# A change to a kernel

A Trainium2 kernel in raw Bass. Each change is traced through the code before it is run; then its result is given, and at the end why.

## The inputs

From the reference program:

~~~python
D_MODEL = 1024
BATCH = 1
SEQ = 512
DEPTH = 2
CHUNK = 64
Q_BLOCK = 128
EPS = 1e-6
GLA_HEADS = 4
GLA_DK = 64
GLA_DV = 128
GLA_RANK = 16
GLA_TAU = 16.0
DSA_HEADS = 4
DSA_HD = 128
IDX_HEADS = 8
IDX_HD = 64
TOPK_MAX = 256
DIFF_HEADS = 4
DIFF_HD = 64
BR_W = 512
N_BRANCH = 3
SIZES = [
    GLA_HEADS * GLA_DK, GLA_HEADS * GLA_DK, GLA_HEADS * GLA_DV, GLA_RANK, BR_W,
    DSA_HEADS * DSA_HD, DSA_HEADS * DSA_HD, DSA_HEADS * DSA_HD,
    IDX_HEADS * IDX_HD, IDX_HD, IDX_HEADS, BR_W,
    DIFF_HEADS * 2 * DIFF_HD, DIFF_HEADS * 2 * DIFF_HD, DIFF_HEADS * 2 * DIFF_HD, BR_W,
    N_BRANCH * D_MODEL,
]
N_IN = int(sum(SIZES))
SPLIT_AT = [int(s) for s in np.cumsum(SIZES)[:-1]]
F32 = jnp.float32
MIX_WIDTH = D_MODEL
POOL_WIDTH = D_MODEL // 2
POOL_WINDOWS = (2, 4, 8, 16)
POOL_GROUPS = len(POOL_WINDOWS)
POOL_GC = POOL_WIDTH // POOL_GROUPS
HEAD_DIM = 64
NSA_HEADS = (MIX_WIDTH - POOL_WIDTH) // HEAD_DIM
KV_GROUPS = 2
CMP_LEN = 32
CMP_STRIDE = 16
def setup_inputs(seed=0):
    out = dict(first_inputs(seed))
    for name, value in second_inputs(seed + 1).items():
        if name != "x":
            out[name + "_2"] = value
    return out
def setup_inputs(seed=0):
    import zlib
    import numpy as np
    out = dict(_drawn_inputs(seed))
    spreads = {}
    factors = {'gla_norm_g': 5.658,
     'dsa_qn_g': 8.0,
     'dsa_kn_g': 8.0,
     'diff_qn_g': 6.488,
     'diff_kn_g': 6.386,
     'diff_lq1': 3.253,
     'diff_lk1': 4.669,
     'b_mod_2': 3.077,
     'norm1_2': 7.665,
     'q_norm_2': 8.0,
     'k_norm_2': 8.0}
    for name, (base, spread) in spreads.items():
        noise = np.random.default_rng([zlib.crc32(name.encode()), seed]).standard_normal(out[name].shape)
        drawn = base * np.exp(spread * noise) if base else spread * noise
        out[name] = __import__('jax').numpy.asarray(drawn.astype(out[name].dtype))
    for name, factor in factors.items():
        out[name] = (out[name] * factor).astype(out[name].dtype)
    return out
~~~

## The kernel

This version passes the check below. Parts that the changes do not touch are left out, as marked.

~~~python
import numpy as np
from contextlib import ExitStack
import concourse.bass as bass
from concourse import mybir
ALU = mybir.AluOpType
ACT = mybir.ActivationFunctionType
F32 = mybir.dt.float32
F32R = mybir.dt.float32r
BF16 = mybir.dt.bfloat16
I32 = mybir.dt.int32
AX = mybir.AxisListType.X
P = 128
DEPTH = 2
T = 512
TILES = T // P
D = 1024
KC = D // P
CHUNK = 64
EPS = 1e-6
NEG = -(2.0 ** 100)
TAKEN = -3.0e38
UNSEEN = -1.0e38
C_GQ, C_GK, C_GV, C_GA, C_GZ = 0, 256, 512, 1024, 1040
C_BQ, C_BK, C_BV, C_IQ, C_IK, C_IW, C_BZ = 1552, 2064, 2576, 3088, 3600, 3664, 3672
C_CQ, C_CK, C_CV, C_CZ, C_GATE = 4184, 4696, 5208, 5720, 6232
GLA_RANK, GLA_DK, GLA_TAU, IDX_HEADS, TOPK = 16, 64, 16.0, 8, 128
E_U, E_Q, E_K, E_V = 0, 512, 1024, 1408
N_V = 408
N_CMP, CMP_LEN, CMP_STRIDE = 31, 32, 16
FF_GROUPS = 8
RAW, SPLIT = 3, 5
WIDTH = [P * (t + 1) for t in range(TILES)]
AT = [sum(WIDTH[:t]) for t in range(TILES)]
SCRATCH = 4
MOD_STEPS = 96
MOD_FIRST = 122
COLS = {}
def _cols():
    n = 0
    for l in range(DEPTH):
        for name, k in (("norm_g", 8), ("dsa_q", 1), ("dsa_k", 1), ("diff_q", 1), ("diff_k", 1),
                        ("norm1", 8), ("norm2", 8), ("pool_scale", 4)):
            COLS[name, l] = n
            n += k
    COLS["c"] = n
    return n + 8
N_COLS = _cols()
def unit(name, l, block, col, n, slices, rows=D, w="w_in", row0=0, act="h"):
    quarters, chunks = (1, KC) if name == "small" else (rows // 256, 2)
    return dict(name=name, l=l, block=block, col=col, n=n, slices=slices, quarters=quarters, chunks=chunks,
                w=w, row0=row0, act=act)
def tok(n=512, c0=0):
    return [("tok", t, c0, n) for t in range(TILES)]
def feat(blocks=4, c0=0):
    return [("feat", b, c0 + b * P, P) for b in range(blocks)]
def halves():
    return [(f"feat{half}", b, b * P, P) for half in range(2) for b in range(4)]
def make_timeline(blocks=(1, 2), layers=DEPTH):
    line, units = [], []
    def sweeps(u):
        units.append(u)
        i = len(units) - 1
        return [("sweep", i, p, q) for p in range(len(u["slices"]) // 2) for q in range(u["quarters"])]
    def weave(main, fill):
        n, m, k = len(main), len(fill), 0
        for i, steps in enumerate(main):
            line.extend(steps)
            upto = (i + 1) * m // n
            line.extend(fill[k:upto])
            k = upto
    def norm_head(stage, first, then=[]):
        early = [[("stats", stage, 0)], [("stats", stage, 1)], [("turn", stage, 0)], [("turn", stage, 1)]]
        last = line[-2:] if line else []
        if last and all(x[0] == "sweep" for x in last):
            del line[-2:]
            line.extend([last[0]] + early[0] + [last[1]] + early[1] + [("stats", stage, 2)] + early[2] + early[3] + [("stats", stage, 3)])
        else:
            line.extend(early[0] + early[1] + [("columns",)] + early[2] + early[3] + [("stats", stage, 2), ("stats", stage, 3)])
            then = [("constants",)] + then
        line.extend(first[0:1] + [("turn", stage, 2)] + first[1:2] + [("turn", stage, 3)] + first[2:4] + then + first[4:])
    if 1 in blocks:
        for l in range(layers):
            U = lambda name, col, n, slices, **k: sweeps(unit(name, l, 1, col, n, slices, **k))
# ... lines 84 to 103 left out
            def branch(b):
                out = []
                for c in range(2):
                    out += U(f"gate{b}{c}", C_GATE + b * D + c * 512, 512, tok())
                    out += U(f"br{b}{c}", c * 512, 512, tok(), rows=512, w=f"w_br{b}", act="y")
                return out
# ... lines 110 to 140 left out
    if 2 in blocks:
        for l in range(layers):
            U = lambda name, col, n, slices, **k: sweeps(unit(name, l, 2, col, n, slices, **k))
# ... lines 144 to 189 left out
    if 2 in blocks:
        where = {}
        for n, step in enumerate(line):
# ... lines 193 to 198 left out
        after = {}
        one, two = where.get((1, 0), []), where.get((2, 0), [])
# ... lines 201 to 204 left out
        old, line = line, []
        for n, step in enumerate([None] + old):
            if step == ("gains", layers - 1):
                line.append(("mod_sum", layers * MOD_STEPS // 4 - 1))
            if n:
                line.append(step)
            for m in after.get(n - 1, []):
                if m % 4 == 2 and m >= 4:
                    line.append(("mod_sum", m // 4 - 1))
                line.append(("mod", m))
    late, out = [], []
    for step in line:
# ... lines 217 to 225 left out
class Ledger:
    def __init__(self, known=None):
        self.count, self.events, self.known = {}, {}, known
        self.sems, self.banks, self.last = {}, {}, {}
    def mark(self, sem, *keys, by=1):
        self.sems[sem.name] = sem
        self.count[sem.name] = self.count.get(sem.name, 0) + by
        for key in keys:
            self.note(key, sem)
        return by
    def note(self, key, sem):
        assert key not in self.events, key
        self.events[key] = (sem.name, self.count[sem.name])
    def now(self, sem):
        return self.count[sem.name]
    def at(self, *key):
        if self.known is None:
            return 1
        return self.known.events[key if len(key) > 1 else key[0]][1]
    def place(self, *key):
        if self.known is None:
            return self.any, 1
        name, value = self.known.events[key if len(key) > 1 else key[0]]
        return self.by_name[name], value
BANK_RINGS = {"proj": ((0,), (1,), (2,), (3,)), "aux": ((4,), (5,), (6,)), "out": ((7,),),
              "pair": ((0, 1), (2, 3), (4, 5)), "aux6": ((6,),)}
def build(nc, a, out, known=None, blocks=(1, 2), layers=DEPTH):
    line, units = make_timeline(blocks, layers)
# ... lines 254 to 258 left out
    G = len(stream)
    L = Ledger(known)
    bank_of = known.banks if known else L.banks
    scr_slot, scr_prev, n, holder = {}, {}, 0, {}
    for step in line:
# ... lines 264 to 276 left out
        elif step[0] in ("k_rope", "q_rope", "cmp_key", "o_turn"):
# ... lines 278 to 286 left out
    for step in line:
# ... lines 288 to 294 left out
    def y_free(step):
        _, l, m, t = step
        if m == "c":
            return [("turned", ("key_turn", l, "ck", TILES - 1))]
        prev = scr_prev["scr", step]
        return [] if prev is None else [("free", prev)]
    def y_at(l, m, t):
        return ybuf[:, t] if m == "c" else scr[:, scr_slot["scr", ("y_tok", l, m, t)]]
    with ExitStack() as ctx:
        def sb(name, shape, dt=F32):
            return ctx.enter_context(nc.sbuf_tensor(name, shape, dt))
        def semaphore(name):
            return ctx.enter_context(nc.semaphore(name))
        product, act_high, act_result = semaphore("product"), semaphore("act_high"), semaphore("act_result")
        dve_result, pool_low = semaphore("dve_result"), semaphore("pool_low")
        const_loaded, x_loaded, old_x_loaded = semaphore("const_loaded"), semaphore("x_loaded"), semaphore("old_x_loaded")
        late_loaded = semaphore("late_loaded")
        vec_loaded, cmp_loaded, rates_loaded = semaphore("vec_loaded"), semaphore("cmp_loaded"), semaphore("rates_loaded")
        mod_loaded, raw_loaded = semaphore("mod_loaded"), [semaphore(f"raw_loaded{i}") for i in range(RAW)]
        cmp_w_loaded = semaphore("cmp_w_loaded")
        x_saved, stored = semaphore("x_saved"), semaphore("stored")
        L.any = product
        L.by_name = {sem.name: sem for sem in (product, act_high, act_result, dve_result, pool_low, x_loaded, *raw_loaded)}
        mark, note, at, place, now = L.mark, L.note, L.at, L.place, L.now
# ... lines 319 to 321 left out
        raw = sb("raw", [P, RAW, 2, 512])
        wh, wl = sb("wh", [P, SPLIT, 2, 512], F32R), sb("wl", [P, SPLIT, 2, 512], F32R)
        scr = sb("scr", [P, SCRATCH, 512])
        tokr = sb("tokr", [P, 2, 512])
        modw, macc = sb("modw", [P, 2, 256]), sb("macc", [P, 2, 256])
        modT = sb("modT", [P, DEPTH, 48])
        gain = sb("gain", [P, 2, KC])
        cact = sb("cact", [P, 16])
# ... lines 330 to 333 left out
        with nc.sbuf_tensor("arena", [P, 64 * 256], F32) as arena:
# ... lines 335 to 350 left out
        ps = ctx.enter_context(nc.psum_tensor("ps", [P, 8, 512], F32))
        ident, sufm, ind, ones_col = cf[:, 0:128], cf[:, 128:256], cf[:, 256:258], cf[:, 258:259]
# ... lines 353 to 356 left out
        def region(kb, *shape, of=None):
            n = int(np.prod(shape))
            v = (arena if of is None else of)[:, kb * 256:kb * 256 + n]
            names = "abcd"[:len(shape)]
            if len(shape) > 1:
                v = v.rearrange(f"p ({' '.join(names)}) -> p {' '.join(names)}",
                                **{m: s for m, s in zip(names[1:], shape[1:])})
            return v
# ... lines 365 to 368 left out
        PR = {"b": region(48, 2, 512), "c": region(16, 4, 512)}
        PT = {"b": region(52, 2, 512), "c": region(24, 2, 512)}
# ... lines 371 to 378 left out
        S = region(40, 2, 8, 128)
        lqk = region(16, 2 * DEPTH * 2, 64)
        cb32 = region(4, 512)
        rows, rows2, rows3 = region(20, 128), region(21, 128), region(22, 128)
# ... lines 383 to 391 left out
        PP, PPT = region(16, 2, 2, 512), region(24, 2, 2, 512)
        ffacc, grow2 = region(0, TILES, D, of=arena2), region(16, D, of=arena2)
        hgain = glag[:, :, :].rearrange("p l (j n) -> p (l j) n", j=2)
        F = [(yTh, yTl), (f2h, f2l)]
        SS = {"ek": 4, "eq": 5, "bq": 0, "bk": 1, "cq": 2, "ck": 3}
        def q_scale(m, t, h, c):
            n = 4 * t + h if m == "b" else 8 * t + 2 * h + c
            return stat[:, SS[m + "q"], n:n + 1]
        def piece(buffer, slot, u):
            v = buffer[:, slot].rearrange("p c n -> p (c n)")
            return v.rearrange("p (c n) -> p c n", c=u["chunks"])[:, :, 0:u["n"]]
        def col(name, l, k=0, n=1):
            c = COLS[name, l] + k if name != "c" else COLS["c"] + k
            return colT[:, c:c + n]
        def y_parts(step):
            _, l, m, t = step
            y = y_at(l, m, t)
            if m != "a":
                return [(y, ps[:, bank_of.get(("value", l, m, t), 0)], z_[m][:, t])]
            heads = lambda v, odd: v.rearrange("p (n o d) -> p n o d", n=2, o=2)[:, :, odd]
            return [(heads(y, odd), ps[:, bank_of.get((("gla_out", l, t), odd), 0), 0:256].rearrange("p (n d) -> p n d", n=2),
                     heads(z_[m][:, t], odd)) for odd in range(2)]
# ... lines 414 to 420 left out
        def _(sp):
            def load_weights(g):
                u, q = stream[g]
                if g >= RAW:
                    sp.wait_ge(pool_low, at("low", g - RAW))
                slot = g % RAW
                src = w_src[u["w"]](u)[u["row0"] + 256 * q:u["row0"] + 256 * q + P * u["chunks"], :]
                src = src.rearrange("(c p) n -> p c n", p=P)
                if u["name"] == "small":
                    sp.dma_start(piece(raw, slot, u)[:, :, 0:16], src[:, :, C_GA:C_GA + 16]).then_inc(raw_loaded[slot], mark(raw_loaded[slot], by=16))
                    sp.dma_start(piece(raw, slot, u)[:, :, 16:88], src[:, :, C_IK:C_IK + 72])\
                        .then_inc(raw_loaded[slot], mark(raw_loaded[slot], ("raw", g), by=16))
                else:
                    sp.dma_start(raw[:, slot, :, 0:u["n"]], src[:, :, u["col"]:u["col"] + u["n"]])\
                        .then_inc(raw_loaded[slot], mark(raw_loaded[slot], ("raw", g), by=16))
            sp.dma_start(cf[:], a["cf"]).then_inc(const_loaded, mark(const_loaded, by=16))
            for t in range(TILES):
                sp.dma_start(xm[:, t], a["x"][0, t * P:(t + 1) * P, :]).then_inc(x_loaded, mark(x_loaded, by=16))
            for (name, l), r in [(k, v) for k, v in COLS.items() if isinstance(k, tuple)]:
                src = {"norm_g": "norm_g", "dsa_q": "dsa_qn_g", "dsa_k": "dsa_kn_g", "diff_q": "diff_qn_g",
                       "diff_k": "diff_kn_g", "norm1": "norm1_2", "norm2": "norm2_2",
                       "pool_scale": "pool_scale_2"}[name]
                if name.startswith("diff"):
                    for half in range(2):
                        sp.dma_start(rows[r:r + 1, half * 64:half * 64 + 64], a[src][l:l + 1, :])\
                            .then_inc(const_loaded, mark(const_loaded, by=16))
                else:
                    v = a[src][l].rearrange("(k p) -> k p", p=P)
                    sp.dma_start(rows[r:r + v.shape[0], :], v).then_inc(const_loaded, mark(const_loaded, by=16))
            r = COLS["c"]
            sp.dma_start(rows[r:r + 8, :], a["c_2"][0].rearrange("(k p) -> k p", p=P))\
                .then_inc(const_loaded, mark(const_loaded, by=16))
# ... lines 453 to 458 left out
            def load_mod(m):
                l, piece, pairs = m // MOD_STEPS, m % MOD_STEPS // 4, m % 4
                c = slice(256 * piece, 256 * piece + 256)
                if m > 0:
                    sp.wait_ge(dve_result, at("mod", m - 1))
                src = a["w_mod_2"][l, 256 * pairs:256 * pairs + 256, c].rearrange("(c p) n -> p c n", p=P)
                sp.dma_start(modw[:], src).then_inc(mod_loaded, mark(mod_loaded, ("modw", m), by=16))
            issued = min(RAW, G)
            for g in range(issued):
                load_weights(g)
            for step in line:
                if step[0] == "sweep":
                    _, i, p, q = step
                    while issued <= min(start[i] + q + SPLIT + RAW if p == len(units[i]["slices"]) // 2 - 1
                                        else start[i] + SPLIT + RAW - 1, G - 1):
                        load_weights(issued)
                        issued += 1
                elif step[0] == "stats" and step[1][0] == "n" and step[1][1] > 0:
                    l, t = step[1][1], step[2]
                    sp.wait_ge(*place("x", ("n", l), t))
                    sp.dma_start(a["x_kept"][l, t], xm[:, t]).then_inc(x_saved, mark(x_saved, ("saved", l, t), by=16))
                elif step[0] == "constants":
                    sp.dma_start(cb32, a["cb"]).then_inc(late_loaded, mark(late_loaded, by=16))
                    for l in range(DEPTH):
                        sp.dma_start(rows3[48 * l:48 * l + 48, :], a["b_mod_2"][l].rearrange("(k p) -> k p", p=P))\
                            .then_inc(late_loaded, mark(late_loaded, by=16))
                        sp.dma_start(glag[:, l], a["gla_norm_g"][l].partition_broadcast(P)).then_inc(late_loaded, mark(late_loaded, by=16))
                        for j, name in enumerate(("diff_lq1", "diff_lk1", "diff_lq2", "diff_lk2")):
                            sp.dma_start(lqk[:, 4 * l + j], a[name][l].partition_broadcast(P))\
                                .then_inc(late_loaded, mark(late_loaded, by=16))
                    for l in range(DEPTH):
                        for kv in range(2):
                            j = 16 * (2 * l + kv)
                            for hf in range(2):
                                sp.dma_start(rows2[j:j + 16, hf * 64:hf * 64 + 64],
                                             a["cmp_pe_2"][l, kv, hf * 16:hf * 16 + 16, :]).then_inc(late_loaded, mark(late_loaded, by=16))
                    note("late consts", late_loaded)
                    if 2 in blocks:
                        load_mod(0)
                elif step[0] == "vectors":
                    l = step[1]
                    if l > 0:
                        sp.wait_ge(product, at("rates", l - 1, TILES - 1))
                    sp.dma_start(wab[0:16], a["gla_wa2"][l]).then_inc(rates_loaded, mark(rates_loaded, by=16))
                    sp.dma_start(wab[16:17], a["gla_ba"][l:l + 1, :]).then_inc(rates_loaded, mark(rates_loaded, ("wab", l), by=16))
                elif step[0] == "mod":
                    if step[1] + 1 < MOD_STEPS * layers:
                        load_mod(step[1] + 1)
                elif step[0] == "layer":
# ... lines 508 to 511 left out
                    elif 1 in blocks:
                        sp.wait_ge(product, at("merged_turned", layers - 1, 0))
                    vl = lambda dst, src: sp.dma_start(dst, src).then_inc(vec_loaded, mark(vec_loaded, by=16))
                    vl(rot, a["rot"].rearrange("(t p) n -> p t n", p=P))
                    vl(hgain[:, 0], a["q_norm_2"][l].partition_broadcast(P))
                    for j in range(3):
                        vl(hgain[:, 1 + j], a["k_norm_2"][l, (1, 2, 0)[j]].partition_broadcast(P))
                    note(("rope_loaded", l), vec_loaded)
                    vl = lambda dst, src: sp.dma_start(dst, src).then_inc(cmp_w_loaded, mark(cmp_w_loaded, by=16))
                    for kv in range(2):
                        for hf in range(2):
# ... lines 523 to 526 left out
                elif step[0] == "cmp_hidden" and step[2] == 1:
                    l = step[1]
                    sp.wait_ge(dve_result, at("cX", l, 0))
                    sp.wait_ge(dve_result, at("cX", l, 1))
                    sp.dma_start(poolw, a["pool_w_2"][l].rearrange("g c d -> c g d")).then_inc(cmp_loaded, mark(cmp_loaded, ("poolw", l), by=16))
                elif step[0] == "merge_turn":
                    _, l, t = step
# ... lines 534 to 536 left out
                    else:
                        for tt in range(TILES):
                            sp.wait_ge(x_saved, at("all_saved", l))
                        src = a["x_kept"][l, t]
                    sp.dma_start(xm[:, t], src).then_inc(old_x_loaded, mark(old_x_loaded, by=16))
                    if t == TILES - 1:
                        for tt in range(TILES):
# ... lines 544 to 546 left out
            for t in range(TILES):
                sp.wait_ge(*place("x", "end", t))
                sp.dma_start(out[0, t * P:(t + 1) * P, :], xm[:, t]).then_inc(stored, mark(stored, by=16))
            sp.wait_ge(stored, now(stored))
        @block.gpsimd
        def _(pool):
            for g in range(G):
                u = stream[g][0]
                pool.wait_ge(act_high, at("high", g))
                pool.tensor_tensor(piece(wl, g % SPLIT, u), piece(raw, g % RAW, u),
                                   piece(wh, g % SPLIT, u).bitcast(F32), ALU.subtract)\
                    .then_inc(pool_low, mark(pool_low, ("low", g)))
        @block.tensor
        def _(pe):
            turn = {}
            def bank(ring, key):
                n = turn.get(ring, 0)
                turn[ring] = n + 1
                b = BANK_RINGS[ring][n % len(BANK_RINGS[ring])]
                for x in b:
                    if x in L.last:
                        pe.wait_ge(*place("free", L.last[x]))
                    L.last[x] = key
                L.banks[key] = b[0]
                return ps[:, b[0]:b[0] + 2] if len(b) == 2 else ps[:, b[0]]
            def turn4(dst, src, n=4):
                for c in range(n):
                    last = pe.transpose(dst[:, c * P:(c + 1) * P], src[:, c * P:(c + 1) * P], ident)
                return last
            def sweep(i, p, q):
                u = units[i]
                g = start[i] + q
                pair = u["slices"][2 * p:2 * p + 2]
                pe.wait_ge(pool_low, at("low", g))
                Ah, Al = (yTh, yTl) if u["act"] == "y" else (hTh, hTl)
                if u["act"] == "ff":
# ... lines 583 to 586 left out
                for k, (mode, idx, c0, n) in enumerate(pair):
# ... lines 588 to 607 left out
                    for c in range(u["chunks"]):
                        x = 2 * q + c
                        for n_pass, (A, W) in enumerate(((Ah, wh), (Ah, wl), (Al, wh))):
                            w = piece(W, g % SPLIT, u)[:, c]
# ... lines 612 to 629 left out
                    if keys:
                        last.then_inc(product, mark(product, *keys))
            pe.wait_ge(const_loaded, at("consts"))
            for step in line:
                kind = step[0]
# ... lines 635 to 640 left out
                elif kind == "constants":
                    b = bank("aux", "late cols")
                    pe.wait_ge(late_loaded, at("late consts"))
                    pe.transpose(b[:, 256:352], rows3[0:96, :], ident[0:96, 0:96])
                    pe.transpose(b[:, 128:192], rows2[0:64, :], ident[0:64, 0:64])\
# ... lines 646 to 726 left out
                elif kind == "logits":
                    _, l, m, t, h, c = step
                    W = WIDTH[t]
# ... lines 730 to 762 left out
                elif kind == "mod_sum":
                    b = bank("aux", step)
                    j = step[1]
                    pe.wait_ge(dve_result, at("mod", 4 * j + 3))
                    for c in range(2):
                        last = pe.matmul(b[:, c:c + 1], macc[:, j % 2, c * P:(c + 1) * P], ones_col, start=True, stop=True)
                    last.then_inc(product, mark(product, ("mod_sum", j)))
# ... lines 770 to 846 left out
                elif kind == "pair_logits":
                    _, l, t, h = step
                    W = WIDTH[t]
# ... lines 850 to 907 left out
        def _(act):
            def high(g):
                u = stream[g][0]
                act.wait_ge(*place("raw", g))
                if g >= SPLIT:
                    act.wait_ge(product, at("used", g - SPLIT))
                act.activation(piece(wh, g % SPLIT, u), piece(raw, g % RAW, u), ACT.Copy)\
                    .then_inc(act_high, mark(act_high, ("high", g)))
            for g in range(RAW):
                high(g)
            made = [RAW]
            def scratch(key):
                if scr_prev[key] is not None:
                    act.wait_ge(*place("free", scr_prev[key]))
                return scr[:, scr_slot[key]]
# ... lines 923 to 1002 left out
            for step in line:
# ... lines 1004 to 1013 left out
                elif kind == "constants":
                    if 2 in blocks:
                        act.wait_ge(dve_result, at("cols"))
                        act.activation(cact[:, 8:16], col("c", 0, 0, 8), ACT.Tanh, scale=0.5).then_inc(act_result, mark(act_result, "c_tanh"))
# ... lines 1018 to 1033 left out
                elif kind in ("q_turn", "key_turn"):
# ... lines 1035 to 1039 left out
                    act.wait_ge(product, at("turned", step))
                    act.wait_ge(dve_result, at("cols"))
                    act.activation(dst, ps[:, bank_of.get(step, 0)].rearrange("p (h n) -> p h n", h=4), ACT.Copy,
                                   scale=col(name, l)).then_inc(act_result, mark(act_result, (r + "T", l, m, t), ("free", step)))
                elif kind == "small_turn":
                    _, l, t = step
# ... lines 1046 to 1090 left out
                elif kind == "logits":
                    _, l, m, t, h, c = step
                    W = WIDTH[t]
# ... lines 1094 to 1209 left out
        def _(dve):
# ... lines 1211 to 1329 left out
                        dve.tensor_tensor(dst, dst, g, ALU.add).then_inc(dve_result, mark(dve_result, ("free", gate), *fin))
# ... lines 1331 to 1338 left out
            def rotate(x, tmp, table, nh, rows=P):
                for half in range(2):
                    sine = table[:, 64 + 32 * half:96 + 32 * half].unsqueeze(1).to_broadcast([rows, nh, 32])
                    dve.tensor_tensor(tmp[:, :, 32 * half:32 * half + 32], x[:, :, 32 - 32 * half:64 - 32 * half],
                                      sine, ALU.mult).then_inc(dve_result, mark(dve_result))
                    dve.wait_ge(dve_result, now(dve_result))
                dve.tensor_tensor(x, x, table[:, 0:64].unsqueeze(1).to_broadcast([rows, nh, 64]), ALU.mult)\
                    .then_inc(dve_result, mark(dve_result))
                dve.wait_ge(dve_result, now(dve_result))
            for step in line:
# ... lines 1349 to 1354 left out
                elif kind == "columns":
                    dve.wait_ge(product, at("rows_turned"))
                    dve.tensor_copy(colT[:], ps[:, bank_of.get("cols", 0), 0:N_COLS])\
                        .then_inc(dve_result, mark(dve_result, "cols", ("free", "cols")))
                    dve.wait_ge(dve_result, now(dve_result))
                elif kind == "constants":
                    dve.wait_ge(late_loaded, at("late consts"))
                    dve.tensor_copy(cb[:], cb32).then_inc(dve_result, mark(dve_result, "masks"))
                    dve.wait_ge(dve_result, now(dve_result))
# ... lines 1364 to 1376 left out
                    dve.wait_ge(product, at("late_rows_turned"))
                    dve.tensor_copy(peT[:], ps[:, bank_of.get("late cols", 0), 128:192]).then_inc(dve_result, mark(dve_result))
                    dve.wait_ge(dve_result, now(dve_result))
                    dve.tensor_copy(modT[:, :, :], ps[:, bank_of.get("late cols", 0), 256:352].rearrange("p (l k) -> p l k", l=DEPTH))\
                        .then_inc(dve_result, mark(dve_result, ("free", "late cols")))
                    dve.wait_ge(dve_result, now(dve_result))
                    if 2 in blocks:
                        dve.wait_ge(act_result, at("c_tanh"))
                        dve.scalar_tensor_tensor(cact[:, 0:8], cact[:, 8:16], 1.0, col("c", 0, 0, 8), ALU.add, ALU.mult)\
                            .then_inc(dve_result, mark(dve_result))
                        dve.wait_ge(dve_result, now(dve_result))
                        dve.tensor_scalar(cact[:, 0:8], cact[:, 0:8], 0.5, None, ALU.mult).then_inc(dve_result, mark(dve_result))
# ... lines 1389 to 1466 left out
                elif kind == "index":
                    _, l, t, h = step
                    key = ("scr", step)
                    W = WIDTH[t]
# ... lines 1471 to 1475 left out
                        dve.tensor_scalar(s, r, w, None, ALU.mult).then_inc(dve_result, mark(dve_result, ("free", key)))
# ... lines 1477 to 1587 left out
                elif kind == "prob":
                    _, l, m, t, h = step
                    W = WIDTH[t]
# ... lines 1591 to 1614 left out
                elif kind == "mod":
                    m = step[1]
                    pair, j = m % 4, m // 4
                    acc = macc[:, j % 2]
                    dve.wait_ge(mod_loaded, at("modw", m))
                    if pair == 0 and j >= 2:
                        dve.wait_ge(product, at("mod_sum", j - 2))
                    for c in range(2):
                        k = 2 * pair + c
                        if k == 0:
                            dve.tensor_scalar(acc, modw[:, c], cact[:, k:k + 1], None, ALU.mult)\
                                .then_inc(dve_result, mark(dve_result))
                            dve.wait_ge(dve_result, now(dve_result))
                        else:
                            dve.scalar_tensor_tensor(acc, modw[:, c], cact[:, k:k + 1], acc, ALU.mult, ALU.add)\
                                .then_inc(dve_result, mark(dve_result, *([("mod", m)] if c else [])))
                            dve.wait_ge(dve_result, now(dve_result))
                elif kind == "mod_sum":
                    j = step[1]
                    dve.wait_ge(product, at("mod_sum", j))
                    two = modT[:, j // 24, 2 * (j % 24):2 * (j % 24) + 2]
                    dve.tensor_tensor(two, two, ps[:, bank_of.get(step, 0), 0:2], ALU.add)\
                        .then_inc(dve_result, mark(dve_result, ("free", step), *([("modT", j // 24)] if j % 24 == 23 else [])))
                    dve.wait_ge(dve_result, now(dve_result))
                elif kind == "gains":
                    l = step[1]
                    for j, (name, lo) in enumerate((("norm1", 8), ("norm2", 32))):
# ... lines 1642 to 1737 left out
                    dve.tensor_tensor(tmp, x3, tmp, ALU.add).then_inc(dve_result, mark(dve_result, ("free", key)))
# ... lines 1739 to 1744 left out
                elif kind == "pool":
                    _, l, g = step
                    keys = [("scr", step, 0), ("scr", step, 1)]
                    A = [scr[:, scr_slot[k]] for k in keys]
# ... lines 1749 to 1860 left out
INPUTS = ["x", "norm_g", "w_in", "gla_wa2", "gla_ba", "gla_norm_g", "dsa_qn_g", "dsa_kn_g", "diff_qn_g", "diff_kn_g",
# ... lines 1862 to 1864 left out
def constants():
    cf = np.zeros((P, 452), np.float32)
    r = np.arange(P)
    cf[:, 0:128] = np.eye(P)
    cf[:, 128:256] = (r[:, None] > r[None, :]) & (r[:, None] // CHUNK == r[None, :] // CHUNK)
    cf[:, 256:258] = r[:, None] // CHUNK == np.arange(2)[None, :]
    cf[:, 258] = 1.0
    def rotation(pos):
        inv = np.float32(10000.0) ** (-np.arange(32, dtype=np.float32) * np.float32(2.0) / np.float32(64))
        ang = pos.astype(np.float32)[:, None] * inv[None, :].astype(np.float32)
        c, s = np.cos(ang), np.sin(ang)
        return np.concatenate([c, c, -s, s], axis=1).astype(np.float32)
    ends = np.arange(N_CMP) * CMP_STRIDE + CMP_LEN - 1
    cf[0:N_CMP, 259:387] = rotation(ends)
    for g in range(4):
        cf[:, 387 + 16 * g:387 + 16 * g + 16] = 1.0 / np.minimum(np.arange(16) + 1, 2 << g)
    cf[:, 451] = r >= CMP_LEN - 1
    cb = np.zeros((P, 512), np.float32)
    cb[:, 256:384] = np.where(r[None, :] > r[:, None], NEG, 0.0)
    for t in range(TILES):
        cb[:, 384 + 32 * t:384 + 32 * t + 31] = np.where(ends[None, :] > (t * P + r)[:, None], NEG, 0.0)
        cb[:, 384 + 32 * t + 31] = NEG
    cb[:, 0:128] = np.eye(P)
    cb[0:64, 192:256] = NEG
    return {"cf": cf, "cb": cb, "rot": rotation(np.arange(T))}
def program(draft, nc, arrays, result, **options):
    def tensors(nc):
        a = {n: nc.dram_tensor(f"in_{n}_dram", x.shape, mybir.dt.from_np(x.dtype), kind="ExternalInput").ap()
             for n, x in arrays.items()}
        a["x_kept"] = nc.dram_tensor("x_kept", (DEPTH, TILES, P, D), F32, kind="Internal").ap()
        return a, nc.dram_tensor("out_0_dram", result, F32, kind="ExternalOutput").ap()
    known = build(draft, *tensors(draft), **options)
    build(nc, *tensors(nc), known=known, **options)
def kernel(**inputs):
    import concourse.bacc as bacc
    from concourse.bass_utils import run_bass_kernel_spmd
    nc, draft = (bacc.Bacc("TRN2", target_bir_lowering=False, num_devices=1) for _ in range(2))
    arrays = {n: np.ascontiguousarray(inputs[n]) for n in INPUTS} | constants()
    program(draft, nc, arrays, arrays["x"].shape)
    r = run_bass_kernel_spmd(nc, [{f"in_{n}_dram": x for n, x in arrays.items()}], core_ids=[0])
    return r.results[0]["out_0_dram"]
~~~

## The check

Each version is built for the chip and then run in the instruction-level simulator with its race detector on. The run must end, and the outputs must be finite and agree with the reference within bounds. A version can fail by a data race, a semaphore race, a deadlock, NaN or inf, wrong values, a read of memory that it has not written, or a refusal by the build. The simulator fills memory that was never written with NaN and refuses most reads of bytes that still belong to an earlier tile.

## Change 1, to the kernel above

~~~diff
--- before.py
+++ after.py
@@ -28,12 +28,13 @@
 N_V = 408
 N_CMP, CMP_LEN, CMP_STRIDE = 31, 32, 16
 FF_GROUPS = 8
-RAW, SPLIT = 3, 5
+RING, SPLIT = 6, 5
+MODS = 2
 WIDTH = [P * (t + 1) for t in range(TILES)]
 AT = [sum(WIDTH[:t]) for t in range(TILES)]
 SCRATCH = 4
-MOD_STEPS = 96
-MOD_FIRST = 122
+MOD_STEPS = 48
+MOD_FIRST = 61
 COLS = {}
 def _cols():
     n = 0
@@ -42,8 +43,7 @@
                         ("norm1", 8), ("norm2", 8), ("pool_scale", 4)):
             COLS[name, l] = n
             n += k
-    COLS["c"] = n
-    return n + 8
+    return n
 N_COLS = _cols()
 def unit(name, l, block, col, n, slices, rows=D, w="w_in", row0=0, act="h"):
     quarters, chunks = (1, KC) if name == "small" else (rows // 256, 2)
@@ -204,14 +204,9 @@
             after.setdefault(n, []).append(m)
         old, line = line, []
         for n, step in enumerate([None] + old):
-            if step == ("gains", layers - 1):
-                line.append(("mod_sum", layers * MOD_STEPS // 4 - 1))
             if n:
                 line.append(step)
-            for m in after.get(n - 1, []):
-                if m % 4 == 2 and m >= 4:
-                    line.append(("mod_sum", m // 4 - 1))
-                line.append(("mod", m))
+            line.extend([("mod", m) for m in after.get(n - 1, [])])
     late, out = [], []
     for step in line:
         out.append(step)
@@ -310,7 +305,7 @@
         const_loaded, x_loaded, old_x_loaded = semaphore("const_loaded"), semaphore("x_loaded"), semaphore("old_x_loaded")
         late_loaded = semaphore("late_loaded")
         vec_loaded, cmp_loaded, rates_loaded = semaphore("vec_loaded"), semaphore("cmp_loaded"), semaphore("rates_loaded")
-        mod_loaded, raw_loaded = semaphore("mod_loaded"), [semaphore(f"raw_loaded{i}") for i in range(RAW)]
+        mod_loaded, raw_loaded = [semaphore(f"mod_loaded{i}") for i in range(MODS)], [semaphore(f"raw_loaded{i}") for i in range(RING)]
         cmp_w_loaded = semaphore("cmp_w_loaded")
         x_saved, stored = semaphore("x_saved"), semaphore("stored")
         L.any = product
@@ -319,14 +314,13 @@
         xm = sb("xm", [P, TILES, D])
         hTh, hTl = sb("hTh", [P, KC, T], F32R), sb("hTl", [P, KC, T], F32R)
         yTh, yTl = sb("yTh", [P, 4, T], F32R), sb("yTl", [P, 4, T], F32R)
-        raw = sb("raw", [P, RAW, 2, 512])
-        wh, wl = sb("wh", [P, SPLIT, 2, 512], F32R), sb("wl", [P, SPLIT, 2, 512], F32R)
+        wh, wl = sb("wh", [P, SPLIT, 2, 512], F32R), sb("wl", [P, RING, 2, 512], F32R)
+        raw = wl[:, :, :, :].bitcast(F32)
         scr = sb("scr", [P, SCRATCH, 512])
         tokr = sb("tokr", [P, 2, 512])
-        modw, macc = sb("modw", [P, 2, 256]), sb("macc", [P, 2, 256])
-        modT = sb("modT", [P, DEPTH, 48])
+        modw, cact = sb("modw", [P, MODS, D]), sb("cact", [P, D])
+        modT, modb = sb("modT", [P, DEPTH, 48]), sb("modb", [P, DEPTH, 48])
         gain = sb("gain", [P, 2, KC])
-        cact = sb("cact", [P, 16])
         peT = sb("peT", [P, 64])
         gts = sb("gts", [P, TILES, 24])
         w2s = sb("w2s", [64, 2, 64])
@@ -401,7 +395,7 @@
             v = buffer[:, slot].rearrange("p c n -> p (c n)")
             return v.rearrange("p (c n) -> p c n", c=u["chunks"])[:, :, 0:u["n"]]
         def col(name, l, k=0, n=1):
-            c = COLS[name, l] + k if name != "c" else COLS["c"] + k
+            c = COLS[name, l] + k
             return colT[:, c:c + n]
         def y_parts(step):
             _, l, m, t = step
@@ -421,22 +415,22 @@
         def _(sp):
             def load_weights(g):
                 u, q = stream[g]
-                if g >= RAW:
-                    sp.wait_ge(pool_low, at("low", g - RAW))
-                slot = g % RAW
+                if g >= RING:
+                    sp.wait_ge(product, at("used", g - RING))
+                slot = g % RING
                 src = w_src[u["w"]](u)[u["row0"] + 256 * q:u["row0"] + 256 * q + P * u["chunks"], :]
-                src = src.rearrange("(c p) n -> p c n", p=P)
+                src = src.rearrange("(c p) n -> p c n", p=P).bitcast(F32R)
                 if u["name"] == "small":
-                    sp.dma_start(piece(raw, slot, u)[:, :, 0:16], src[:, :, C_GA:C_GA + 16]).then_inc(raw_loaded[slot], mark(raw_loaded[slot], by=16))
-                    sp.dma_start(piece(raw, slot, u)[:, :, 16:88], src[:, :, C_IK:C_IK + 72])\
+                    sp.dma_start(piece(wl, slot, u)[:, :, 0:16], src[:, :, C_GA:C_GA + 16]).then_inc(raw_loaded[slot], mark(raw_loaded[slot], by=16))
+                    sp.dma_start(piece(wl, slot, u)[:, :, 16:88], src[:, :, C_IK:C_IK + 72])\
                         .then_inc(raw_loaded[slot], mark(raw_loaded[slot], ("raw", g), by=16))
                 else:
-                    sp.dma_start(raw[:, slot, :, 0:u["n"]], src[:, :, u["col"]:u["col"] + u["n"]])\
+                    sp.dma_start(wl[:, slot, :, 0:u["n"]], src[:, :, u["col"]:u["col"] + u["n"]])\
                         .then_inc(raw_loaded[slot], mark(raw_loaded[slot], ("raw", g), by=16))
             sp.dma_start(cf[:], a["cf"]).then_inc(const_loaded, mark(const_loaded, by=16))
             for t in range(TILES):
                 sp.dma_start(xm[:, t], a["x"][0, t * P:(t + 1) * P, :]).then_inc(x_loaded, mark(x_loaded, by=16))
-            for (name, l), r in [(k, v) for k, v in COLS.items() if isinstance(k, tuple)]:
+            for (name, l), r in COLS.items():
                 src = {"norm_g": "norm_g", "dsa_q": "dsa_qn_g", "dsa_k": "dsa_kn_g", "diff_q": "diff_qn_g",
                        "diff_k": "diff_kn_g", "norm1": "norm1_2", "norm2": "norm2_2",
                        "pool_scale": "pool_scale_2"}[name]
@@ -447,9 +441,6 @@
                 else:
                     v = a[src][l].rearrange("(k p) -> k p", p=P)
                     sp.dma_start(rows[r:r + v.shape[0], :], v).then_inc(const_loaded, mark(const_loaded, by=16))
-            r = COLS["c"]
-            sp.dma_start(rows[r:r + 8, :], a["c_2"][0].rearrange("(k p) -> k p", p=P))\
-                .then_inc(const_loaded, mark(const_loaded, by=16))
             note("consts", const_loaded)
             for t in range(TILES):
                 note(("x", ("n", 0), t), x_loaded)
@@ -457,20 +448,21 @@
                 if 1 not in blocks:
                     note(("x", ("a", 0), t), x_loaded)
             def load_mod(m):
-                l, piece, pairs = m // MOD_STEPS, m % MOD_STEPS // 4, m % 4
-                c = slice(256 * piece, 256 * piece + 256)
-                if m > 0:
-                    sp.wait_ge(dve_result, at("mod", m - 1))
-                src = a["w_mod_2"][l, 256 * pairs:256 * pairs + 256, c].rearrange("(c p) n -> p c n", p=P)
-                sp.dma_start(modw[:], src).then_inc(mod_loaded, mark(mod_loaded, ("modw", m), by=16))
-            issued = min(RAW, G)
+                l, k = m // MOD_STEPS, m % MOD_STEPS
+                if m == 1:
+                    sp.wait_ge(dve_result, at("c_act"))
+                if m >= MODS:
+                    sp.wait_ge(dve_result, at("mod", m - MODS))
+                sp.dma_start(modw[:, m % MODS], a["w_mod_2"][l, P * k:P * k + P, :])\
+                    .then_inc(mod_loaded[m % MODS], mark(mod_loaded[m % MODS], ("modw", m), by=16))
+            issued = min(RING, G)
             for g in range(issued):
                 load_weights(g)
             for step in line:
                 if step[0] == "sweep":
                     _, i, p, q = step
-                    while issued <= min(start[i] + q + SPLIT + RAW if p == len(units[i]["slices"]) // 2 - 1
-                                        else start[i] + SPLIT + RAW - 1, G - 1):
+                    while issued <= min(start[i] + q + RING if p == len(units[i]["slices"]) // 2 - 1
+                                        else start[i] + RING - 1, G - 1):
                         load_weights(issued)
                         issued += 1
                 elif step[0] == "stats" and step[1][0] == "n" and step[1][1] > 0:
@@ -479,6 +471,7 @@
                     sp.dma_start(a["x_kept"][l, t], xm[:, t]).then_inc(x_saved, mark(x_saved, ("saved", l, t), by=16))
                 elif step[0] == "constants":
                     sp.dma_start(cb32, a["cb"]).then_inc(late_loaded, mark(late_loaded, by=16))
+                    sp.dma_start(cact[:], a["c_2"][0].partition_broadcast(P)).then_inc(late_loaded, mark(late_loaded, by=16))
                     for l in range(DEPTH):
                         sp.dma_start(rows3[48 * l:48 * l + 48, :], a["b_mod_2"][l].rearrange("(k p) -> k p", p=P))\
                             .then_inc(late_loaded, mark(late_loaded, by=16))
@@ -553,7 +546,7 @@
             for g in range(G):
                 u = stream[g][0]
                 pool.wait_ge(act_high, at("high", g))
-                pool.tensor_tensor(piece(wl, g % SPLIT, u), piece(raw, g % RAW, u),
+                pool.tensor_tensor(piece(wl, g % RING, u), piece(raw, g % RING, u),
                                    piece(wh, g % SPLIT, u).bitcast(F32), ALU.subtract)\
                     .then_inc(pool_low, mark(pool_low, ("low", g)))
         @block.tensor
@@ -607,8 +600,8 @@
                             pe.wait_ge(dve_result, at("y", u["l"], "abc"[int(u["name"][2])], t))
                     for c in range(u["chunks"]):
                         x = 2 * q + c
-                        for n_pass, (A, W) in enumerate(((Ah, wh), (Ah, wl), (Al, wh))):
-                            w = piece(W, g % SPLIT, u)[:, c]
+                        for n_pass, (A, W, ring) in enumerate(((Ah, wh, SPLIT), (Ah, wl, RING), (Al, wh, SPLIT))):
+                            w = piece(W, g % ring, u)[:, c]
                             if mode == "tok":
                                 args = (o[:, 0:n], A[:, x, idx * P:(idx + 1) * P], w[:, c0:c0 + n])
                             elif mode == "feat":
@@ -760,13 +753,6 @@
                         last = pe.matmul(b[:, h * P:(h + 1) * P], PT[m][:, n % 2, j * P:(j + 1) * P],
                                          v_[m][:, j, h * P:(h + 1) * P], start=(j == 0), stop=(j == t))
                     last.then_inc(product, mark(product, ("value", l, m, n), *([("out", l, m, t)] if h == 3 else [])))
-                elif kind == "mod_sum":
-                    b = bank("aux", step)
-                    j = step[1]
-                    pe.wait_ge(dve_result, at("mod", 4 * j + 3))
-                    for c in range(2):
-                        last = pe.matmul(b[:, c:c + 1], macc[:, j % 2, c * P:(c + 1) * P], ones_col, start=True, stop=True)
-                    last.then_inc(product, mark(product, ("mod_sum", j)))
                 elif kind == "k_rope":
                     _, l, t = step
                     b = bank("aux", step)
@@ -911,11 +897,11 @@
                 act.wait_ge(*place("raw", g))
                 if g >= SPLIT:
                     act.wait_ge(product, at("used", g - SPLIT))
-                act.activation(piece(wh, g % SPLIT, u), piece(raw, g % RAW, u), ACT.Copy)\
+                act.activation(piece(wh, g % SPLIT, u), piece(raw, g % RING, u), ACT.Copy)\
                     .then_inc(act_high, mark(act_high, ("high", g)))
-            for g in range(RAW):
+            for g in range(3):
                 high(g)
-            made = [RAW]
+            made = [3]
             def scratch(key):
                 if scr_prev[key] is not None:
                     act.wait_ge(*place("free", scr_prev[key]))
@@ -1013,8 +999,8 @@
                         evacuate(i, 2 * p + 1)
                 elif kind == "constants":
                     if 2 in blocks:
-                        act.wait_ge(dve_result, at("cols"))
-                        act.activation(cact[:, 8:16], col("c", 0, 0, 8), ACT.Tanh, scale=0.5).then_inc(act_result, mark(act_result, "c_tanh"))
+                        act.wait_ge(late_loaded, at("late consts"))
+                        act.activation(modw[:, 1], cact[:], ACT.Tanh, scale=0.5).then_inc(act_result, mark(act_result, "c_tanh"))
                     act.wait_ge(dve_result, at("lambda_sums"))
                     act.activation(lam[:, 4:8], lam[:, 0:4], ACT.Exp).then_inc(act_result, mark(act_result, "lambda_exps"))
                 elif kind == "stats":
@@ -1377,15 +1363,13 @@
                     dve.wait_ge(product, at("late_rows_turned"))
                     dve.tensor_copy(peT[:], ps[:, bank_of.get("late cols", 0), 128:192]).then_inc(dve_result, mark(dve_result))
                     dve.wait_ge(dve_result, now(dve_result))
-                    dve.tensor_copy(modT[:, :, :], ps[:, bank_of.get("late cols", 0), 256:352].rearrange("p (l k) -> p l k", l=DEPTH))\
+                    dve.tensor_copy(modb[:, :, :], ps[:, bank_of.get("late cols", 0), 256:352].rearrange("p (l k) -> p l k", l=DEPTH))\
                         .then_inc(dve_result, mark(dve_result, ("free", "late cols")))
                     dve.wait_ge(dve_result, now(dve_result))
                     if 2 in blocks:
                         dve.wait_ge(act_result, at("c_tanh"))
-                        dve.scalar_tensor_tensor(cact[:, 0:8], cact[:, 8:16], 1.0, col("c", 0, 0, 8), ALU.add, ALU.mult)\
-                            .then_inc(dve_result, mark(dve_result))
-                        dve.wait_ge(dve_result, now(dve_result))
-                        dve.tensor_scalar(cact[:, 0:8], cact[:, 0:8], 0.5, None, ALU.mult).then_inc(dve_result, mark(dve_result))
+                        dve.scalar_tensor_tensor(cact[:], modw[:, 1], 1.0, cact[:], ALU.add, ALU.mult)\
+                            .then_inc(dve_result, mark(dve_result, "c_act"))
                         dve.wait_ge(dve_result, now(dve_result))
                     dve.wait_ge(act_result, at("lambda_exps"))
                     for l in range(DEPTH):
@@ -1614,30 +1598,16 @@
                             .then_inc(dve_result, mark(dve_result, ("PT", l, m, n), ("free", step)))
                 elif kind == "mod":
                     m = step[1]
-                    pair, j = m % 4, m // 4
-                    acc = macc[:, j % 2]
-                    dve.wait_ge(mod_loaded, at("modw", m))
-                    if pair == 0 and j >= 2:
-                        dve.wait_ge(product, at("mod_sum", j - 2))
-                    for c in range(2):
-                        k = 2 * pair + c
-                        if k == 0:
-                            dve.tensor_scalar(acc, modw[:, c], cact[:, k:k + 1], None, ALU.mult)\
-                                .then_inc(dve_result, mark(dve_result))
-                            dve.wait_ge(dve_result, now(dve_result))
-                        else:
-                            dve.scalar_tensor_tensor(acc, modw[:, c], cact[:, k:k + 1], acc, ALU.mult, ALU.add)\
-                                .then_inc(dve_result, mark(dve_result, *([("mod", m)] if c else [])))
-                            dve.wait_ge(dve_result, now(dve_result))
-                elif kind == "mod_sum":
-                    j = step[1]
-                    dve.wait_ge(product, at("mod_sum", j))
-                    two = modT[:, j // 24, 2 * (j % 24):2 * (j % 24) + 2]
-                    dve.tensor_tensor(two, two, ps[:, bank_of.get(step, 0), 0:2], ALU.add)\
-                        .then_inc(dve_result, mark(dve_result, ("free", step), *([("modT", j // 24)] if j % 24 == 23 else [])))
-                    dve.wait_ge(dve_result, now(dve_result))
+                    w = modw[:, m % MODS]
+                    dve.wait_ge(mod_loaded[m % MODS], at("modw", m))
+                    dve.scalar_tensor_tensor(w, w, 0.5, cact[:], ALU.mult, ALU.mult,
+                                             accum_out=modT[:, m // MOD_STEPS, m % MOD_STEPS:m % MOD_STEPS + 1])\
+                        .then_inc(dve_result, mark(dve_result, ("mod", m)))
                 elif kind == "gains":
                     l = step[1]
+                    dve.wait_ge(dve_result, at("mod", MOD_STEPS * (l + 1) - 1))
+                    dve.tensor_tensor(modT[:, l], modT[:, l], modb[:, l], ALU.add).then_inc(dve_result, mark(dve_result, ("modT", l)))
+                    dve.wait_ge(dve_result, now(dve_result))
                     for j, (name, lo) in enumerate((("norm1", 8), ("norm2", 32))):
                         dve.scalar_tensor_tensor(gain[:, j], modT[:, l, lo:lo + 8], 1.0, col(name, l, 0, 8),
                                                  ALU.add, ALU.mult).then_inc(dve_result, mark(dve_result))
@@ -1900,6 +1870,7 @@
     from concourse.bass_utils import run_bass_kernel_spmd
     nc, draft = (bacc.Bacc("TRN2", target_bir_lowering=False, num_devices=1) for _ in range(2))
     arrays = {n: np.ascontiguousarray(inputs[n]) for n in INPUTS} | constants()
+    arrays["w_mod_2"] = np.ascontiguousarray(inputs["w_mod_2"].transpose(0, 2, 1))
     program(draft, nc, arrays, arrays["x"].shape)
     r = run_bass_kernel_spmd(nc, [{f"in_{n}_dram": x for n, x in arrays.items()}], core_ids=[0])
     return r.results[0]["out_0_dram"]
~~~

### Trace

1. Hunks, in order.
   - Constants: `RAW` becomes `RING, SPLIT = 6, 5`. `MODS = 2`, `MOD_STEPS = 48` and `MOD_FIRST = 61` are set. `COLS["c"]` goes.
   - Timeline: the `mod_sum` steps go, and the `mod` steps stay.
   - Semaphores: `mod_loaded` becomes a list of two, and `raw_loaded` has six members.
   - Buffers: `raw` is now `wl[:, :, :, :].bitcast(F32)`, with `wl` of six slots. `modw` is `[P, 2, D]` and `cact` is `[P, D]`. `macc` goes and `modb` is new.
   - SP: weights go by DMA straight into the F32R `wl` from `.bitcast(F32R)` sources, after `used` of `g - RING`. `load_mod` takes `[P, D]` rows, and `cact` is loaded by broadcast.
   - Pool and PE: `wl` is indexed modulo 6 and `wh` modulo 5. The PE `mod_sum` goes.
   - ACT: `high` reads `raw` modulo 6. The tanh goes into `modw[:, 1]`.
   - DVE: the bias goes into `modb`, `c_act` is formed, `mod` uses an accumulator output, and `gains` adds `modb`.
   - Host: `w_mod_2` is transposed.

2. Space. `raw` frees 3·2·512·4 = 12288 bytes per partition, and `macc` frees 2048. Growth is `wl` 4096, `modw` 6144, `cact` 4032 and `modb` 384. The net of these is +320 bytes. The total cannot be formed because several allocations are left out, and this growth is small.

3. Do the two rings protect each other? Slot 0 of `wl` takes g = 0, 6, 12.
   - Load 6 waits `product` at `("used", 0)`, so ACT, Pool and PE have finished with slot 0: `used` follows `low`, which follows `high`, which follows `raw`.
   - `wh` slot 0 takes g = 0 and 5. `high(5)` waits `used` 0, and Pool's read of `wh` for 0 precedes `low` 0, which the sweep waits for.
   - At g = 17 the slots are 5 and 2. Load 17 waits `used` 11 and `high(17)` waits `used` 12.
   - For the last g the same formulas hold, since `min(..., G - 1)` ends the loading.

   Reuse of the slots is ordered by `sp.wait_ge(product, at("used", g - RING))` for `wl` and by `act.wait_ge(product, at("used", g - SPLIT))` for `wh`.

4. Is Pool's in-place subtract safe? It reads `piece(raw, g % RING, u)` and writes `piece(wl, g % RING, u)`. Both have the same element size, shape and address, and each Q7 core keeps to its own 16 partitions. ACT has finished reading, by `pool.wait_ge(act_high, at("high", g))`. PE reads only after `low`. This closes.

5. Can SP block on itself? For a four-quarter unit at start s, in its last pair at q = 0, SP may load s+6, which waits `used` s, marked by that same sweep.
   - At q = 3 it may load s+9, which waits `used` s+3.
   - In an earlier pair it stops at s+5, which waits `used` s−1.
   - No wait names a later sweep.
   - ACT starts with three conversions against six loads. Its later advance is left out, as is most of `sweep`, so neither is guessed at.

   The printed waits show no cycle.

6. Can different loads meet one semaphore wait? Each slot has its own `raw_loaded`, and load g+6 is issued only after `used` g. The two DMAs of the `small` unit share a slot, but the waited value is the sum after both, +32. For mod, `mod_loaded[m % MODS]` takes loads m and m+2, and the second waits `mod` m. The Trainium skill's "DMA: Bandwidth & Descriptors" asks for one semaphore per in-flight slot, which is what is used.

7. The mod ring.
   - Load 0 enters slot 0 at `constants`.
   - The tanh uses slot 1 after `late consts`. The DVE reads it into `cact` and marks `c_act`, and load 1 waits exactly that.
   - Load 2 waits `mod` 0, load 50 waits `mod` 48, and load 95 waits `mod` 93. The step `mod` 94 issues load 95, and the guard stops 96.
   - Each instruction reads and writes the same `w` element by element.

   Two successive mods use different `modw` slots and different columns of `modT`, so the missing wait between them covers no shared written byte. `cact` was made visible by the wait after `c_act`.

8. The mod values. Row block k of the transposed matrix is output features 128k to 128k+127. The sum of w·0.5·(tanh(c/2)+1)·c over 1024 inputs is the SiLU product. `modT[:, l, k]` receives it, with 48 columns per layer. `gains` waits `mod` 47 or 95, adds `modb`, marks `modT`, and waits before reading. All columns of the layer are written before that read, provided the left-out placement lines put those mods earlier. `MOD_FIRST` is halved with `MOD_STEPS`, 122/96 = 61/48. Whether `accum_out` on this instruction sums is not stated by the Trainium skill, so this stays a small open point.

9. Removed blocks. The PE's `mod_sum` bank uses and both its `product` waits go together, and the DVE's `("free", step)` goes with them. `col("c", ...)` has no printed user left. `modb` gets its bytes from the same PSUM columns, 256 to 351, before the first gain. This closes.

10. Is every new operand legal for its queue? The old weight DMA wrote `raw`, allocated with the default F32, from an F32 source. The new one is `sp.dma_start(wl[:, slot, :, 0:u["n"]], src[...])`. Its destination is the F32R tensor `wl`, and its source has been given `.bitcast(F32R)`. Does equal naming of the two dtypes make this a plain copy? In the Trainium skill, "DMA: Bandwidth & Descriptors" states that a float32r source is read as float32, so a float32r destination always casts. It adds that a cast during DMA belongs to the software generator on GpSimd alone, and that this split is enforced at build time. The issuer here is `sp`, a hardware-generated queue. The bitcast on `src` does not help, because the source counts as float32 in either case.

11. How early is it met? `for g in range(issued): load_weights(g)` issues g = 0 while the SP block is built. Either branch, `small` through `piece(wl, slot, u)` or the ordinary one, has the F32R destination. The draft build runs the same code, so this comes before any simulation and on every schedule.

12. The other new DMAs. `modw` and `cact` are F32 from F32 sources. The broadcast repeats only the source, which that page allows. Neither raises the dtype question.

13. Weighing. The ring orders, the mod ring and the arithmetic close on printed waits. The one fault found is the F32R destination of a DMA issued from SP, certain on every schedule if the builder applies the stated rule. The doubt is whether equal F32R names on both sides are let through, in which case the kernel looks sound. The forecast is that the build refuses the first weight load.

Verdict before the run: the build refuses it (chance of passing: 35 in 100).

### Result

The version was refused by the build.

~~~text
ValueError: only gpsimd can initiate dmas that cast (dtypes that differ, or float32r to float32r), but attempted to cast in_=AP(tensor=DRamTensorHandle(name='in_w_in_dram', shape=VecI64([2, 1024, 9304]), dtype=dt.float32r, base_partition=0, manual_sbuf_range=None, manual_base_name=None, donated_from=None), offset=1552, ap=[[9304, 128], [1190912, 2], [1, 512]], const_val=None, runtime_checks=(), dep_tracking_offset=None) to out=AP(tensor=SBTensorHandle(name='wl', shape=VecI64([128, 6, 2, 512]), dtype=dt.float32r, base_partition=0, manual_sbuf_range=None, manual_base_name=None, donated_from=None), offset=0, ap=[[6144, 128], [512, 2], [1, 512]], const_val=None, runtime_checks=(), dep_tracking_offset=None)
  line 1866, in program: known = build(draft, *tensors(draft), **options)
  line 414, in build: @block.sync
  line 460, in _: load_weights(g)
  line 428, in load_weights: sp.dma_start(wl[:, slot, :, 0:u["n"]], src[:, :, u["col"]:u["col"] + u["n"]])\
~~~

## Why change 1 failed

Another version passed the same check. Against the failing version:

~~~diff
--- before.py
+++ after.py
@@ -314,8 +314,10 @@
         xm = sb("xm", [P, TILES, D])
         hTh, hTl = sb("hTh", [P, KC, T], F32R), sb("hTl", [P, KC, T], F32R)
         yTh, yTl = sb("yTh", [P, 4, T], F32R), sb("yTl", [P, 4, T], F32R)
-        wh, wl = sb("wh", [P, SPLIT, 2, 512], F32R), sb("wl", [P, RING, 2, 512], F32R)
-        raw = wl[:, :, :, :].bitcast(F32)
+        with nc.sbuf_tensor("raw", [P, RING, 2, 512], F32) as raw:
+            pass
+        wl = sb("wl", [P, RING, 2, 512], F32R)
+        wh = sb("wh", [P, SPLIT, 2, 512], F32R)
         scr = sb("scr", [P, SCRATCH, 512])
         tokr = sb("tokr", [P, 2, 512])
         modw, cact = sb("modw", [P, MODS, D]), sb("cact", [P, D])
@@ -419,13 +421,13 @@
                     sp.wait_ge(product, at("used", g - RING))
                 slot = g % RING
                 src = w_src[u["w"]](u)[u["row0"] + 256 * q:u["row0"] + 256 * q + P * u["chunks"], :]
-                src = src.rearrange("(c p) n -> p c n", p=P).bitcast(F32R)
+                src = src.rearrange("(c p) n -> p c n", p=P)
                 if u["name"] == "small":
-                    sp.dma_start(piece(wl, slot, u)[:, :, 0:16], src[:, :, C_GA:C_GA + 16]).then_inc(raw_loaded[slot], mark(raw_loaded[slot], by=16))
-                    sp.dma_start(piece(wl, slot, u)[:, :, 16:88], src[:, :, C_IK:C_IK + 72])\
+                    sp.dma_start(piece(raw, slot, u)[:, :, 0:16], src[:, :, C_GA:C_GA + 16]).then_inc(raw_loaded[slot], mark(raw_loaded[slot], by=16))
+                    sp.dma_start(piece(raw, slot, u)[:, :, 16:88], src[:, :, C_IK:C_IK + 72])\
                         .then_inc(raw_loaded[slot], mark(raw_loaded[slot], ("raw", g), by=16))
                 else:
-                    sp.dma_start(wl[:, slot, :, 0:u["n"]], src[:, :, u["col"]:u["col"] + u["n"]])\
+                    sp.dma_start(raw[:, slot, :, 0:u["n"]], src[:, :, u["col"]:u["col"] + u["n"]])\
                         .then_inc(raw_loaded[slot], mark(raw_loaded[slot], ("raw", g), by=16))
             sp.dma_start(cf[:], a["cf"]).then_inc(const_loaded, mark(const_loaded, by=16))
             for t in range(TILES):
~~~

The first weight load that SP issues is refused. `wl` is allocated as F32R, and the source is turned to the same dtype by `src.rearrange("(c p) n -> p c n", p=P).bitcast(F32R)`. The call `sp.dma_start(wl[:, slot, :, 0:u["n"]], ...)` therefore goes from float32r to float32r. The message gives the rule: only gpsimd can initiate DMAs that cast, "dtypes that differ, or float32r to float32r". The Trainium skill's DMA page agrees: a float32r source is read as float32, so a float32r destination always casts, and casts are SWDGE only.

The printed offset 1552 equals `C_BQ`, and the destination offset 0 is slot 0. The traceback runs through `for g in range(issued)` in the draft build, so no later line matters.

The second hunk of the repair removes what the message names; no run shows whether it would have passed alone, with `raw` still the F32 bitcast view of `wl`. It drops the bitcast and writes `raw`, so both sides are F32 and the load is a plain copy. The first makes `raw` a separate F32 handle, released at once by `with ... as raw: pass`. `wl`, allocated next with the same shape and element size, likely takes the same bytes, so the in-place subtract is kept. This removes the cast itself and does not merely silence the check.

On a chip. The build refuses this version, so no program exists and nothing reaches a chip.

The trace in hindsight. The forecast was right, and step 10 decided it, with the same pair of dtypes and the same issuing queue that the message names. Step 11 placed it correctly in the first loop of weight loads of the draft build.

Recounted: freed 12288 + 2048, grown 4096 + 6144 + 4032 + 384, net of these +320 bytes; 122/96 = 61/48; load 95 waits `mod` 93.

The result settles the doubt in step 13 whether equal F32R names pass: they do not. Steps 5 and 8 leaned on left-out lines (ACT's later conversions, most of `sweep`, the placement of the mods) and left the summing of `accum_out` open. The refusal came before those; the passing version keeps these lines, so its pass supports them in the simulator.

To carry over. When a change makes a DMA from SP or ACT write a float32r tile directly, check the dtypes of both sides: bitcasting the source to float32r does not make it a plain copy, because a float32r destination always counts as a cast, which only gpsimd may issue.
